# A change to a kernel

A Trainium2 kernel in raw Bass. Each change is traced through the code before it is run; then its result is given, and at the end why.

## The inputs

From the reference program:

~~~python
D_MODEL = 1024
BATCH = 1
SEQ = 128
DEPTH = 2
DEC_BATCH = 1
DEC_SEQ = 512
PAST_LEN = 128
GRID_W = 64
EPS = 1e-6
ROPE_THETA = 10000.0
QBLOCK = 128
NEG_INF = -1e30
NA_HEADS = 6
NA_DH = 64
NA_WIN_R = 8
NA_WIN_C = 16
NA_QB = NA_WIN_C
NA_KB = 2 * NA_WIN_C
NA_WIDTH = NA_HEADS * NA_DH
POOL_WINDOWS = (2, 4, 8, 16)
POOL_G = 64
POOL_WIDTH = POOL_G * len(POOL_WINDOWS)
MLA_HEADS = 6
MLA_NOPE = 64
MLA_ROPE = 32
MLA_QK = MLA_NOPE + MLA_ROPE
MLA_V = 64
MLA_Q_RANK = 256
MLA_KV_RANK = 128
MLA_WIDTH = MLA_HEADS * MLA_V
MIX_WIDTH = NA_WIDTH + POOL_WIDTH + MLA_WIDTH
IN_SPLITS = (NA_WIDTH, NA_WIDTH, NA_WIDTH, POOL_WIDTH, MLA_Q_RANK, MLA_KV_RANK, MLA_ROPE)
IN_WIDTH = sum(IN_SPLITS)
PEER_HEADS = 8
PEER_NKEYS = 128
PEER_NEXP = PEER_NKEYS * PEER_NKEYS
PEER_DKEY = 128
PEER_TOPK = 16
PEER_TOK_BLOCK = 128
kernel_name = 'hybrid_flow_backbone_step'
~~~

The reference program's inputs, by name, type and shape:

~~~text
x_prompt: float32 [1, 128, 1024]
x_sample: float32 [1, 512, 1024]
c: float32 [1, 1024]
cache_nat_k: float32 [1, 2, 128, 6, 64]
cache_nat_v: float32 [1, 2, 128, 6, 64]
cache_mla_ckv: float32 [1, 2, 128, 128]
cache_mla_krope: float32 [1, 2, 128, 32]
c_ctx: float32 [1024]
w_mod: float32 [2, 1024, 6144]
b_mod: float32 [2, 6144]
norm1: float32 [2, 1024]
norm2: float32 [2, 1024]
w_in: float32 [2, 1024, 1824]
na_q_norm: float32 [2, 64]
na_k_norm: float32 [2, 64]
na_rel_bias: float32 [2, 6, 15, 31]
pool_w: float32 [2, 4, 64, 64]
pool_scale: float32 [2, 256]
mla_cq_norm: float32 [2, 256]
mla_ckv_norm: float32 [2, 128]
mla_w_uq: float32 [2, 256, 6, 96]
mla_w_ukv: float32 [2, 128, 6, 128]
mla_q_norm: float32 [2, 96]
mla_k_norm: float32 [2, 96]
w_out: float32 [2, 1024, 1024]
peer_wq: float32 [2, 1024, 1024]
peer_subkeys: float32 [2, 2, 128, 64]
peer_u: float32 [2, 16384, 1024]
peer_v: float32 [2, 16384, 1024]
~~~

## The kernel

This version passes the check below. Parts that the changes do not touch are left out, as marked.

~~~python
import numpy as np
import concourse.bass as bass
from concourse import mybir
from contextlib import ExitStack
P = 128
D = 1024
KC = D // P
LAYERS = 2
NB = 5
CTX = NB
NKB = NB + 1
GRID_W, ROWS, STRIP = 64, 8, 16
# ... lines 13 to 20 left out
QK, ROPE, KVR, QR = 96, 32, 128, 256
PH, NKEYS, TOPK = 8, 128, 16
NEXP = NKEYS * NKEYS
NEG = -1e30
RING = 8
# ... lines 26 to 40 left out
class Steps:
    def __init__(self, sem, steps):
        self.sem, self.no = sem, {step: i + 1 for i, step in enumerate(steps)}
    def at(self, step):
        return self.no[step]
class Buffers:
# ... lines 47 to 51 left out
    def before(self, use):
        i = self.no[use]
        return self.uses[i - self.n] if i >= self.n else None
    def turn(self, use):
# ... lines 56 to 62 left out
    def freed(self, use):
        return self.frees(use), self.turn(use)
# ... lines 65 to 72 left out
def build(nc, x_prompt, x_sample, c, c_ctx, cache_nat_k, cache_nat_v, cache_mla_ckv, cache_mla_krope,
# ... lines 74 to 76 left out
    f32, u32, i32 = mybir.dt.float32, mybir.dt.uint32, mybir.dt.int32
    ALU, ACT, AX = mybir.AluOpType, mybir.ActivationFunctionType, mybir.AxisListType
    with ExitStack() as ctx:
        def sb(name, free, dt=f32, parts=P):
            return ctx.enter_context(nc.sbuf_tensor(name, [parts, free], dt))
        sems = {}
        def sem(name):
            if name not in sems:
                sems[name] = ctx.enter_context(nc.semaphore(name))
            return sems[name]
        X = sb("x", NB * D)
        HO = sb("h_or_mixed", NB * D)
        WR = sb("weight_ring", SLOTS * KC * 512)
        QKN = sb("na_qk_or_gates", 3 * NB * P + 3 * NKB * P)
        PR = sb("mla_qkv_or_expert_rows", RING * D + PH * NB * P)
        SC = sb("scratch", 4608)
# ... lines 93 to 99 left out
        krope = sb("rope_keys", NKB * ROPE)
        sk_raw = sb("subkeys", P)
        skT = sb("subkeys_t", 2 * NKEYS)
        ident = sb("ident", P)
        mpp = sb("prompt_pooling", 4 * P)
        masks = sb("masks", 4 * SPAN)
        sct = sb("silu_cond", 2 * KC)
        AB = sb("mod_cols", 4 * 16)
        abt = sb("mod_tmp", 16)
        half = sb("minus_half", 8)
        stat = sb("stat_sums", 4 * 8)
        stp = sb("stat_biased", 4 * 8)
        rst = sb("stat_rstd", 4 * 8)
        nmax = sb("neg_max", 2)
        rsum = sb("row_sums", 2 * HEADS)
# ... lines 115 to 122 stand in the diff
        gel = sb("gelu_dots", 2 * TOPK)
        wgt = sb("expert_weights", 2 * TOPK)
        def xb(b):
            return X[:, b * D:(b + 1) * D]
        def hT(b, k):
            return HO[:, b * D + k * P:b * D + (k + 1) * P]
# ... lines 129 to 134 left out
        gate_row = QKN[:, 0:4 * D].rearrange("p (g c n) -> p g c n", g=2, c=2)
# ... lines 136 to 145 left out
        ring = PR[:, 0:RING * D].rearrange("p (s n) -> p s n", s=RING)
        pq_T = PR[:, RING * D:].rearrange("p (h t) -> p h t", h=PH)
        pool_in = SC[:, 0:NB * POOL_W].rearrange("p (b n) -> p b n", b=NB)
        sq = SC[:, 1280:1280 + 576]
        qnb = [SC[:, 1856 + 576 * i:1856 + 576 * (i + 1)] for i in range(2)]
        d_T = SC[0:POOL_G, 3008:3008 + 2 * NB * P].rearrange("p (g t) -> p g t", g=2)
        turned = SC[:, 3008:3008 + HEADS * ROPE].rearrange("p (h e) -> p h e", h=HEADS)
        prob = [SC[:, 640 * i:640 * (i + 1)] for i in range(2)]
        prob_T = [SC[:, 1280 + 640 * i:1280 + 640 * (i + 1)].rearrange("p (k q) -> p k q", k=5) for i in range(2)]
# ... lines 155 to 161 stand in the diff
                        ("flat", 16), ("nmx", 1), ("sum", 1), ("inv", 1)):
            tk[name] = SC[:, t_o:t_o + n]
            t_o += n
        w_uq = GB[:, 0:1152].rearrange("p (k n) -> p k n", k=2)
        w_ukv = GB[:, 1152:1920]
        ropes = GB[:, 1920:1920 + 256].rearrange("p (b s n) -> p b s n", b=4, s=2)
# ... lines 168 to 176 stand in the diff
        UNITS = NB * PH
        UROWS = 2 * TOPK
        NORMED = NB * 2
        PAIRS_NA = sum(1 for kind, b, h in items if kind == "na" and b)
# ... lines 181 to 218 left out
        def family(name, n):
            return [sem(f"{name}{i}") for i in range(n)]
        prods = Buffers(family("products_full", 2), family("products_free", 2), mm_uses)
# ... lines 222 to 259 left out
        gained = Steps(sem("gain_applied"), [k for k in qn_uses if k[0] != "D"])
# ... lines 261 to 264 left out
        values_ready, assembled = sem("mla_values_ready"), sem("keys_assembled")
        bias_added, mask_added = sem("bias_added"), sem("mask_added")
        maxima, inv_ready = sem("maxima_ready"), sem("inv_sums_ready")
        head_attended = sem("head_attended")
# ... lines 269 to 281 stand in the diff
            l, name = q // len(CHUNKS), CHUNKS[q % len(CHUNKS)][0]
            if name in "ABCDE":
                return prods.filled((name, l, NB - 1))
            if name[0] == "P":
# ... lines 286 to 296 left out
        def rows_scaled(key):
            k, l, b = key
            if k in ("n1", "n2"):
                return tokens_scaled.sem, tokens_scaled.at(key)
# ... lines 301 to 312 left out
        def _(sp):
            for b in range(NB):
                sp.dma_start(xb(b), x_prompt if b == 0 else x_sample[(b - 1) * P:b * P, :]).then_inc(x_in, 16)
            def weights(l, names):
                arrays = {"mod": w_mod, "in": w_in, "out": w_out, "q": peer_wq}
                for name, arr, first, n in CHUNKS:
# ... lines 319 to 323 left out
                    if arr == "pool":
                        dst, src = wr(q), t_pool[:, 8 * first:8 * first + 8, :]
                    else:
                        dst, src = wr(q, n), arrays[arr][l, :, first:first + n].rearrange("(k p) n -> p k n", p=P)
                    sp.dma_start(dst, src).then_inc(weights_in[q % SLOTS], 16)
            for l in range(LAYERS):
# ... lines 330 to 357 left out
                    sp.wait_ge(x_updated.sem, x_updated.at(("peer", l - 1, NB - 1)))
# ... lines 359 to 371 left out
                for h in range(HEADS):
                    for r in range(ROWS):
                        src = bass.AP(tensor=rel_bias.tensor,
# ... lines 375 to 379 left out
                sp.wait_ge(x_updated.sem, x_updated.at(("peer", LAYERS - 1, b)))
# ... lines 381 to 386 left out
        def _(pool):
# ... lines 388 to 392 left out
            g.affine_select(out=ident[:, :], in_=ident[:, :], compare_op=ALU.not_equal, fill=1.0,
                            base=0, pattern=[[-1, P]], channel_multiplier=1).then_inc(setup, 1)
# ... lines 395 to 408 left out
            def rope(key, done):
# ... lines 410 to 412 left out
                for s in range(2):
                    src = v.rearrange("p h (a s i) -> p h a s i", a=2, s=2)[:, :, :, 1 - s, :]
# ... lines 415 to 421 left out
                pool.wait_ge(rope_step, 5 * done - 1)
                g.tensor_tensor(v, v, cos, ALU.mult).then_inc(rope_step, 1)
                pool.wait_ge(rope_step, 5 * done)
                g.tensor_tensor(v, v, turned, ALU.add).then_inc(roped.sem, 1)
                pool.wait_ge(roped.sem, done)
            for l in range(LAYERS):
# ... lines 428 to 434 left out
                for b in range(NB + 1):
                    if b < NB:
                        rstd(("D", l, b), 1, 1.0 / QR, EPS)
                    if b >= 1:
                        rstd(("uq", l, b - 1), HEADS, 1.0, QK * EPS)
                        if b >= 2:
                            rope(("uq", l, b - 1), roped.at(("uq", l, b - 1)))
                for b in range(NKB + 1):
                    if b < NB:
                        rstd(("E", l, b), 1, 1.0 / KVR, EPS)
                    if b >= 1:
                        rstd(("ukv", l, b - 1), HEADS, 1.0 / QK, EPS)
                        if 1 <= b - 1 < NB:
                            rope(("ukv", l, b - 1), roped.at(("ukv", l, b - 1)))
                for b in range(NB):
                    rstd(("n2", l, b), 1, 1.0 / D, EPS)
                for b in range(NB):
                    with pool.Fori(0, PH // 2) as it:
                        for e in range(2):
# ... lines 454 to 461 stand in the diff
                                    ring[:, n % RING, :], None, peer_u if r < TOPK else peer_v,
                                    bass.IndirectOffsetOnAxis(ap=idx_st[:, k:k + 1], axis=0),
                                ).then_inc(row_in[n % RING], 16)
        @block.scalar
        def _(sc):
            a_ = nc.scalar
            def norm(k, l, b):
                key = (k, l, b)
                if xns.before(key):
                    kb, lb, bb = xns.before(key)
                    sc.wait_ge(*flips.filled((kb, lb, bb, 1)))
                if stats.before(key):
                    sc.wait_ge(rstd_ready.sem, rstd_ready.at(stats.before(key)))
                a_.activation(xn[xns.slot(key)], xb(b), ACT.Square,
                              accum_out=stat_cols(stat, key, 1)).then_inc(stats.fills(key), 1)
# ... lines 477 to 490 left out
            def square_sum(key, n, src):
                squares_free(key)
                sc.wait_ge(rstd_ready.sem, rstd_ready.at(stats.before(key)))
                sc.wait_ge(*prods.filled(key))
                a_.activation(sq[:, 0:n], src, ACT.Square,
                              accum_out=stat_cols(stat, key, 1)).then_inc(stats.fills(key), 1)
            for l in range(LAYERS):
# ... lines 498 to 503 left out
                            sc.wait_ge(x_updated.sem, x_updated.at(("peer", l - 1, NB - 1)))
# ... lines 505 to 540 left out
                for b in range(NB + 2):
                    if b < NB:
                        square_sum(("D", l, b), QR, bank(("D", l, b))[:, POOL_W:POOL_W + QR])
                    if 1 <= b <= NB:
# ... lines 545 to 550 left out
                        for j in range(2):
                            ins = a_.activation(lat_T[:, j, :], tbank(use)[:, j * P:(j + 1) * P], ACT.Copy,
                                                scale=cols[:, V_CQ + j:V_CQ + j + 1])
# ... lines 554 to 590 left out
                for i in range(ITEMS + 1):
                    if i < ITEMS:
# ... lines 593 to 597 left out
                        if i >= 2:
                            last = len(pt_parts(*items[i - 2][:2])) - 1
# ... lines 600 to 604 left out
                        a_.activation(prob[i % 2][:, 0:n], sp_(use)[:, :, :].rearrange("p a n -> p (a n)")[:, 0:n],
                                      ACT.Exp, bias=nmax[:, i % 2:i % 2 + 1],
                                      accum_out=rsum[:, rs:rs + 1]).then_inc(pairs.frees(use), 1)
# ... lines 608 to 617 left out
                def gates(which):
                    for j in range(2):
                        for cnd in range(2):
                            use = ("g", l, which, j, cnd)
                            sc.wait_ge(*prods.filled(use))
                            a_.activation(gate_row[:, which, cnd, j * 512:(j + 1) * 512], bank(use),
                                          ACT.Copy).then_inc(prods.frees(use), 1)
                gates(0)
                for b in range(NB + 1):
                    if b < NB:
# ... lines 628 to 630 left out
                        for part in range(2):
                            use = ("ot", l, b, part)
                            sc.wait_ge(*flips.filled(use))
                            a_.activation(o_T[ots.slot((l, b))][:, 4 * part:4 * part + 4, :],
                                          tbank(use).rearrange("p (k t) -> p k t", k=4),
                                          ACT.Copy).then_inc(flips.frees(use), 1)
                        sc.wait_ge(x_updated.sem, x_updated.at(("mixer", l, b, 1)))
# ... lines 638 to 644 left out
                for h in range(PH):
                    for part in range(2):
                        use = ("q", l, h, part)
                        lo, hi = (0, P) if part == 0 else (P, NB * P)
                        sc.wait_ge(*prods.filled(use))
                        a_.activation(pq_T[:, h, lo:hi], bank(use)[:, 0:hi - lo],
                                      ACT.Copy).then_inc(prods.frees(use), 1)
                def gate_exp(unit):
# ... lines 653 to 670 stand in the diff
            def heads(ap, n=HEADS):
                return ap.rearrange("p (h e) -> p h e", h=n)
            def mod_cols(l, k):
                use = ("mc", l, k)
# ... lines 675 to 677 left out
                def col(j):
                    return cols[:, j:j + KC].unsqueeze(2).broadcast_to([P, KC, 2])
                def two(ap):
                    return ap.rearrange("p (j c) -> p j c", c=2)
                v_.tensor_tensor(two(AB[:, a0 + 16:a0 + 32]), two(ps[:, 0:16]), col(V_BMOD + jsh), ALU.add)
                v_.tensor_tensor(two(abt[:, :]), two(ps[:, 16:32]), col(V_BMOD + jsh + KC),
                                 ALU.add).then_inc(flips.frees(use), 1)
                dve.wait_ge(*flips.freed(use))
                v_.scalar_tensor_tensor(out=two(AB[:, a0:a0 + 16]), in0=two(abt[:, :]), scalar=1.0,
                                        in1=col(g0), op0=ALU.add, op1=ALU.mult).then_inc(mod_ready, 1)
                dve.wait_ge(mod_ready, 2 * l + (1 if k == "n1" else 2))
            def norm(k, l, b):
                key = (k, l, b)
                dve.wait_ge(rstd_ready.sem, rstd_ready.at(key))
                v_.tensor_scalar(xn[xns.slot(key)], xb(b), stat_cols(rst, key, 1), None,
                                 ALU.mult).then_inc(tokens_scaled.sem, 1)
            def norm_evac(k, l, b):
# ... lines 695 to 697 left out
                for kk in range(4):
                    ga, sh = a0 + 2 * kk + cnd, a0 + 16 + 2 * kk + cnd
                    ins = v_.tensor_scalar(hT(b, kk), tbank(use)[:, kk * P:(kk + 1) * P],
                                           AB[:, ga:ga + 1], AB[:, sh:sh + 1], ALU.mult, ALU.add)
                ins.then_inc(flips.frees(use), 1)
            def head_sums(key, view):
                dve.wait_ge(squares.sem, squares.at(key))
                if stats.before(key):
                    dve.wait_ge(rstd_ready.sem, rstd_ready.at(stats.before(key)))
                v_.tensor_reduce(stat_cols(stat, key, HEADS), view, AX.X, ALU.add).then_inc(stats.fills(key), 1)
            def qn_free(key):
                if qns.before(key):
                    dve.wait_ge(*flips.filled(flipped(qns.before(key))))
            def per_head(key, dst, src, h0, n):
                r = stat_cols(rst, key, 8)[:, h0:h0 + n]
                return v_.tensor_tensor(dst, src, r.unsqueeze(2).broadcast_to(list(src.shape)), ALU.mult)
            def gain_mul(key, view, g0, n):
                g = gains[:, g0:g0 + n]
# ... lines 716 to 778 stand in the diff
                use = ("vec", l)
                dve.wait_ge(*flips.filled(use))
                v_.tensor_copy(cols[:, :], tbank(use)[:, 0:P]).then_inc(flips.frees(use), 1)
                if l == 0:
                    dve.wait_ge(*flips.freed(use))
                    dve.sem_inc(vec_cols, 1)
                use = ("subk", l)
                dve.wait_ge(*flips.filled(use))
                v_.tensor_copy(skT[0:64, 0:NKEYS], tbank(use)[0:64, 0:P])
                v_.tensor_copy(skT[64:P, NKEYS:], tbank(use)[64:P, 0:P]).then_inc(flips.frees(use), 1)
                dve.wait_ge(*flips.freed(("vec", l)))
# ... lines 790 to 796 left out
                for ch, g0 in (("A", G_NQ), ("B", G_NK)):
                    for b in range(NB):
# ... lines 799 to 804 left out
                        dve.wait_ge(rstd_ready.sem, rstd_ready.at(key))
                        per_head(key, rows_, heads(bank(key)[:, 0:WIDTH]), 0, HEADS).then_inc(prods.frees(key), 1)
                        dve.wait_ge(*prods.freed(key))
# ... lines 808 to 830 left out
                for b in range(NKB + 1):
# ... lines 832 to 842 left out
                    if b >= 1:
                        key, before = ("ukv", l, b - 1), qns.before(("ukv", l, b - 1))
# ... lines 845 to 872 left out
                for i in range(ITEMS + 3):
# ... lines 874 to 912 left out
                    if i >= 3 and items[i - 3][2] == HEADS - 1:
# ... lines 914 to 917 left out
                        v_.reciprocal(rinv[:, :], rsum[:, rs:rs + HEADS]).then_inc(inv_ready, 1)
                        dve.wait_ge(inv_ready, rss.no[rkey] + 1)
                        a0 = b * D + (0 if kind == "na" else WIDTH + POOL_W)
                        v_.tensor_tensor(heads(HO[:, a0:a0 + WIDTH]), heads(bank(use)[:, 0:WIDTH]),
                                         rinv[:, :].unsqueeze(2).broadcast_to([P, HEADS, DH]),
                                         ALU.mult).then_inc(prods.frees(use), 1)
                mod_cols(l, "n2")
                for b in range(NB + 1):
                    if b < NB:
                        for j in range(2):
                            use, step = ("o", l, b, j), ("mixer", l, b, j)
                            if b == 0:
                                dve.wait_ge(*prods.freed(("g", l, 0, j, 1)))
                            if j or b:
                                dve.wait_ge(x_updated.sem, x_updated.at(step) - 1)
                            dve.wait_ge(*prods.filled(use))
                            v_.tensor_tensor(gated, bank(use), gate_row[:, 0, min(b, 1), j * 512:(j + 1) * 512],
                                             ALU.mult).then_inc(prods.frees(use), 1)
                            xs = X[:, b * D + j * 512:b * D + (j + 1) * 512]
                            dve.wait_ge(*prods.freed(use))
                            v_.tensor_tensor(xs, xs, gated, ALU.add).then_inc(x_updated.sem, 1)
                        norm("n2", l, b)
                    if b >= 1:
# ... lines 941 to 1001 stand in the diff
            def prod_bank(use):
                if prods.before(use):
                    pe.wait_ge(*prods.freed(prods.before(use)))
                return bank(use)
            def flip_bank(use):
                if flips.before(use):
                    pe.wait_ge(*flips.freed(flips.before(use)))
                return tbank(use)
            def pair_banks(use):
                if pairs.before(use):
                    pe.wait_ge(*pairs.freed(pairs.before(use)))
# ... lines 1013 to 1019 left out
            def block_T(k, l, b):
                x_ = xn[xns.slot((k, l, b))]
                pe.wait_ge(tokens_scaled.sem, tokens_scaled.at((k, l, b)))
                for hf in range(2):
                    transposes((k, l, b, hf), [x_[:, (4 * hf + j) * P:(4 * hf + j + 1) * P] for j in range(4)])
            def heads_T(name, key):
                k, l, b = key
                if 1 <= b < NB:
                    pe.wait_ge(roped.sem, roped.at(key))
                else:
                    pe.wait_ge(gained.sem, gained.at(key))
# ... lines 1031 to 1033 left out
            def mod_columns(l, k, names):
                use = ("mc", l, k)
                dst = flip_bank(use)
                for j, name in enumerate(names):
# ... lines 1038 to 1040 left out
                    for g in range(4):
                        for kk in range(KC):
                            col = (4 * j + g) * 2
# ... lines 1044 to 1047 left out
            def gate_rows(l, which, names):
                for j, name in enumerate(names):
# ... lines 1050 to 1052 left out
                    for cnd in range(2):
                        use = ("g", l, which, j, cnd)
                        dst = prod_bank(use)
                        for g in range(4):
                            row = V_BMOD + (2 if which == 0 else 5) * KC + 4 * j + g
# ... lines 1058 to 1075 left out
            for l in range(LAYERS):
# ... lines 1077 to 1215 left out
                for b in range(NB + 1):
                    if b < NB:
                        if b == 0:
                            pe.wait_ge(*prods.freed(("pv", l, "na", NB - 1)))
                        for hf in range(2):
                            transposes(("ot", l, b, hf), [mixed(b, 4 * hf + j) for j in range(4)])
                        pe.wait_ge(*flips.freed(("ot", l, b, 0)))
                        pe.wait_ge(*flips.freed(("ot", l, b, 1)))
# ... lines 1224 to 1235 left out
                pe.wait_ge(*flips.freed(("n2", l, NB - 1, 0)))
                pe.wait_ge(*flips.freed(("n2", l, NB - 1, 1)))
                h_blocks = HO[:, :].rearrange("p (b k t) -> p b k t", b=NB, k=KC)
                for h in range(PH):
# ... lines 1240 to 1242 left out
                        pe.wait_ge(*chunk_in(q))
                    for part, (b0, b1) in enumerate(((0, 1), (1, NB))):
                        use = ("q", l, h, part)
                        dst = prod_bank(use)
                        for kk in range(KC):
# ... lines 1248 to 1270 stand in the diff
        out = np.zeros((len(POOLS), n, n), np.float32)
        for i, w in enumerate(POOLS):
            lo, hi = np.clip(t - w // 2, 0, n), np.clip(t + (w - w // 2), 0, n)
            inside = (t[:, None] >= lo[None]) & (t[:, None] < hi[None])
# ... lines 1275 to 1277 left out
    at = (np.arange(ROWS)[None, :, None] * GRID_W + np.arange(4)[:, None, None] * STRIP
          + np.arange(STRIP)[None, None, :]).reshape(-1)
    sample = pooling(n)[:, at][:, :, at]
    sample = sample.reshape(4, 4, P, n).transpose(2, 0, 1, 3).reshape(P, 16, n)
    prompt = pooling(P).transpose(1, 0, 2).reshape(P, 4 * P)
    inv = (10000.0 ** (-np.arange(0, ROPE // 2, 2, dtype=np.float32) / (ROPE // 2))).astype(np.float32)
    ang = [pos.astype(np.float32)[:, None] * inv for pos in (at // GRID_W, at % GRID_W)]
# ... lines 1285 to 1338 left out
~~~

## The check

Each version is built for the chip and then run in the instruction-level simulator with its race detector on. The run must end, and the outputs must be finite and agree with the reference within bounds. A version can fail by a data race, a semaphore race, a deadlock, NaN or inf, wrong values, a read of memory that it has not written, or a refusal by the build. The simulator fills memory that was never written with NaN and refuses most reads of bytes that still belong to an earlier tile.

## Change 1, to the kernel above

~~~diff
--- before.py
+++ after.py
@@ -115,8 +115,9 @@
         rinv = sb("inv_sums", HEADS)
         iota_i = sb("iota_i", 16, i32)
         iota = sb("iota", 16)
-        idx_all = sb("next_experts", PH * TOPK)
-        gate_all = sb("next_gates", PH * TOPK)
+        idx_next = sb("next_experts", 2 * TOPK)
+        gate_next = sb("next_gates", 2 * TOPK)
+        diags = sb("weight_diagonals", TOPK * P)
         idx_st = sb("experts", 2 * TOPK, u32)
         gate_st = sb("gates", 2 * TOPK)
         dots = sb("dots", 2 * TOPK)
@@ -155,7 +156,7 @@
         o_T = [SC[:, D * i:D * (i + 1)].rearrange("p (k t) -> p k t", k=KC) for i in range(2)]
         xn = [SC[:, 2048 + D * i:2048 + D * (i + 1)] for i in range(2)]
         gated = SC[:, 4096:4608]
-        junk = SC[:, 0:D]
+        block_sum = SC[:, 0:D]
         tk, t_o = {}, D
         for name, n in (("left", 256), ("cand", 256), ("left2", 256), ("hot", 512), ("sv", 32), ("si", 32),
                         ("sif", 32), ("tv", 16), ("tj", 16), ("ab", 32), ("abf", 32), ("pick", 32), ("ex", 16),
@@ -168,9 +169,12 @@
         bias = GB[:, :].rearrange("p (h r j) -> p h r j", h=HEADS, r=ROWS)
         def pp(name):
             return ctx.enter_context(nc.psum_tensor(name, [P, 2, 512], f32))
-        mm, pair, tt = pp("products"), [pp("scores0"), pp("scores1")], pp("transposes")
+        mm, pair0 = pp("products"), pp("scores0")
+        rest = ctx.enter_context(nc.psum_tensor("scores1_transposes", [P, 4, 512], f32))
+        pair, tt = [pair0, rest[:, 0:2, :]], rest[:, 2:4, :]
         tokens = mm[:, :, :].rearrange("p a n -> p (a n)")
-        acc = pair[0][:, :, :].rearrange("p a n -> p (a n)")
+        acc = pair0[:, :, :].rearrange("p a n -> p (a n)")
+        key_scores = rest[:, :, :].rearrange("p a n -> p (a n)")
         items = attention_items()
         ITEMS = len(items)
         CH = {(l, name): l * len(CHUNKS) + i for l in range(LAYERS) for i, (name, *_) in enumerate(CHUNKS)}
@@ -269,13 +273,14 @@
         x_updated = Steps(sem("x_updated"), [s for l in range(LAYERS) for s in
                                              [("mixer", l, b, j) for b in range(NB) for j in range(2)]
                                              + [("peer", l, b) for b in range(NB)]])
-        tokens_ready, peer_sums = sem("peer_tokens"), sem("peer_sums")
+        tokens_ready, sum_gated = sem("peer_tokens"), sem("peer_sum_gated")
         row_in = family("row_in", RING)
-        row_used, idx_ready = sem("rows_used"), sem("experts_ready")
-        gelu_ready = sem("gelu_ready")
+        u_used, v_used = sem("u_rows_used"), sem("v_rows_used")
+        idx_ready, gelu_ready, weights_ready = sem("experts_ready"), sem("gelu_ready"), sem("expert_weights_ready")
+        gates_staged, diag_ready, sum_copied = sem("gates_staged"), sem("diagonals_ready"), sem("peer_sum_copied")
         top_ready, gexp_ready = sem("top_ready"), sem("gate_exp_ready")
         topk_step, steps_allowed = sem("topk_step"), sem("steps_allowed")
-        score_full, score_free = family("peer_scores_full", 2), family("peer_scores_free", 2)
+        score_full, score_free = sem("peer_scores_full"), sem("peer_scores_free")
         def chunk_in(q):
             return weights_in[q % SLOTS], 16 * (q // SLOTS + 1)
         def chunk_used(q):
@@ -454,8 +459,13 @@
                             pool.wait_ge(idx_ready, it * 2 + (l * UNITS + b * PH + e + 1))
                             for r in range(UROWS):
                                 n = e * UROWS + r
-                                before = (l * UNITS + b * PH) * UROWS + n
-                                pool.wait_ge(row_used, it * (2 * UROWS) + (before + 1))
+                                rows_before = it * (2 * TOPK) + (l * UNITS + b * PH + e) * TOPK
+                                if r % UROWS < RING:
+                                    pool.wait_ge(v_used, rows_before + (r + 1))
+                                elif r < UROWS - RING:
+                                    pool.wait_ge(u_used, rows_before + (r - RING + 1))
+                                else:
+                                    pool.wait_ge(v_used, rows_before + (r - TOPK + 1))
                                 pool.sem_inc(sem("gathers_allowed"), 1)
                                 k = e * TOPK + r % TOPK
                                 g.indirect_dma_start(
@@ -653,18 +663,34 @@
                     sc.wait_ge(top_ready, unit)
                     a_.activation(tk["ex"], tk["tv"], ACT.Exp, bias=tk["nmx"],
                                   accum_out=tk["sum"]).then_inc(gexp_ready, 1)
-                with sc.Fori(0, PH // 2) as it:
+                def peer_pair(it, first_unit, ahead=True):
                     for e in range(2):
-                        gate_exp(it * 2 + (l * UNITS + e + 1))
+                        unit = it * 2 + (first_unit + e)
+                        sc.wait_ge(u_used, unit * TOPK + TOPK)
+                        a_.activation(gel[:, e * TOPK:(e + 1) * TOPK], dots[:, e * TOPK:(e + 1) * TOPK],
+                                      ACT.Gelu_apprx_tanh).then_inc(gelu_ready, 1)
+                        sc.wait_ge(v_used, unit * TOPK + RING)
+                        sc.wait_ge(weights_ready, unit + 1)
+                        for k in range(TOPK):
+                            w = e * TOPK + k
+                            a_.activation(diags[:, k * P:(k + 1) * P], ident[:, :], ACT.Copy,
+                                          scale=wgt[:, w:w + 1]).then_inc(diag_ready, 1)
+                        if ahead:
+                            gate_exp(unit + 3)
+                for unit in range(2):
+                    gate_exp(l * UNITS + unit + 1)
                 for b in range(NB):
-                    with sc.Fori(0, PH // 2) as it:
-                        for e in range(2):
-                            sc.wait_ge(row_used, it * (2 * UROWS) + (
-                                (l * UNITS + b * PH + e) * UROWS + TOPK + RING))
-                            a_.activation(gel[:, e * TOPK:(e + 1) * TOPK], dots[:, e * TOPK:(e + 1) * TOPK],
-                                          ACT.Gelu_apprx_tanh).then_inc(gelu_ready, 1)
-                            if b + 1 < NB:
-                                gate_exp(it * 2 + (l * UNITS + (b + 1) * PH + e + 1))
+                    if b + 1 < NB:
+                        with sc.Fori(0, PH // 2) as it:
+                            peer_pair(it, l * UNITS + b * PH)
+                    else:
+                        with sc.Fori(0, PH // 2 - 1) as it:
+                            peer_pair(it, l * UNITS + b * PH)
+                        peer_pair(PH // 2 - 1, l * UNITS + b * PH, ahead=False)
+                    if b:
+                        sc.wait_ge(x_updated.sem, x_updated.at(("peer", l, b - 1)))
+                    sc.wait_ge(v_used, (l * UNITS + (b + 1) * PH) * TOPK + RING)
+                    a_.activation(block_sum, acc, ACT.Copy).then_inc(sum_copied, 1)
         @block.vector
         def _(dve):
             v_ = nc.vector
@@ -716,63 +742,69 @@
                 if len(view.shape) == 3:
                     g = g.unsqueeze(1).broadcast_to(list(view.shape))
                 v_.tensor_tensor(view, view, g, ALU.mult).then_inc(gained.sem, 1)
-            STEPS = 26
-            steps = [0]
-            def topk_unit(e, layer, first_unit, turn, entry):
-                base = steps[0]
-                def T(ins):
+            STEPS = 15
+            def topk_unit(e, layer, unit, turn, head):
+                done = [0]
+                def step(ins, waited=True, fence=False):
                     ins.then_inc(topk_step, 1)
-                    steps[0] += 1
-                    dve.wait_ge(topk_step, turn * (2 * STEPS) + steps[0])
-                    dve.sem_inc(steps_allowed, 1)
-                dve.wait_ge(score_full[e], turn + (first_unit // 2 + 1))
+                    done[0] += 1
+                    if waited:
+                        dve.wait_ge(topk_step, unit * STEPS + done[0])
+                    if fence:
+                        dve.sem_inc(steps_allowed, 1)
+                dve.wait_ge(score_full, unit + 1)
                 dve.sem_inc(steps_allowed, 1)
+                src = [key_scores[:, bass.ds(head * (2 * NKEYS) + p * NKEYS, NKEYS)] for p in range(2)]
+                left = [tk["left"][:, p * NKEYS:(p + 1) * NKEYS] for p in range(2)]
+                sv = [tk["sv"][:, 16 * p:16 * p + 16] for p in range(2)]
+                si = [tk["si"].bitcast(u32)[:, 16 * p:16 * p + 16] for p in range(2)]
+                v_.max(sv[0][:, 0:8], src[0])
+                step(v_.max(sv[1][:, 0:8], src[1]), fence=True)
                 for p in range(2):
-                    src = pair[1][:, e, p * NKEYS:(p + 1) * NKEYS]
-                    left = tk["left"][:, p * NKEYS:(p + 1) * NKEYS]
-                    sv, si = tk["sv"][:, 16 * p:16 * p + 16], tk["si"].bitcast(u32)[:, 16 * p:16 * p + 16]
-                    T(v_.max(sv[:, 0:8], src))
-                    T(v_.max_index(si[:, 0:8], sv[:, 0:8], src))
-                    T(v_.match_replace(left, sv[:, 0:8], src, -3.0e38))
-                    T(v_.max(sv[:, 8:16], left))
-                    T(v_.max_index(si[:, 8:16], sv[:, 8:16], left))
-                v_.tensor_copy(tk["sif"], tk["si"].bitcast(u32)).then_inc(score_free[e], 1)
-                dve.wait_ge(score_free[e], turn + (first_unit // 2 + 1))
+                    v_.match_replace(left[p], sv[p][:, 0:8], src[p], -3.0e38)
+                v_.max_index(si[0][:, 0:8], sv[0][:, 0:8], src[0])
+                v_.max_index(si[1][:, 0:8], sv[1][:, 0:8], src[1]).then_inc(score_free, 1)
+                dve.wait_ge(score_free, unit + 1)
+                dve.sem_inc(steps_allowed, 1)
+                v_.max(sv[0][:, 8:16], left[0])
+                step(v_.max(sv[1][:, 8:16], left[1]), fence=True)
+                v_.max_index(si[0][:, 8:16], sv[0][:, 8:16], left[0])
+                v_.max_index(si[1][:, 8:16], sv[1][:, 8:16], left[1])
                 s0 = tk["sv"][:, 0:16].unsqueeze(2).broadcast_to([P, 16, 16])
                 s1 = tk["sv"][:, 16:32].unsqueeze(1).broadcast_to([P, 16, 16])
-                T(v_.tensor_tensor(tk["cand"].rearrange("p (a b) -> p a b", a=16), s0, s1, ALU.add))
+                step(v_.tensor_tensor(tk["cand"].rearrange("p (a b) -> p a b", a=16), s0, s1, ALU.add), fence=True)
                 tv, tj = tk["tv"], tk["tj"].bitcast(u32)
-                T(v_.max(tv[:, 0:8], tk["cand"]))
-                T(v_.max_index(tj[:, 0:8], tv[:, 0:8], tk["cand"]))
-                T(v_.match_replace(tk["left2"], tv[:, 0:8], tk["cand"], -3.0e38))
-                T(v_.max(tv[:, 8:16], tk["left2"]))
-                T(v_.max_index(tj[:, 8:16], tv[:, 8:16], tk["left2"]))
+                step(v_.max(tv[:, 0:8], tk["cand"]), fence=True)
+                v_.match_replace(tk["left2"], tv[:, 0:8], tk["cand"], -3.0e38)
+                v_.max_index(tj[:, 0:8], tv[:, 0:8], tk["cand"])
+                step(v_.tensor_copy(tk["sif"], tk["si"].bitcast(u32)), fence=True)
+                step(v_.max(tv[:, 8:16], tk["left2"]), fence=True)
+                v_.max_index(tj[:, 8:16], tv[:, 8:16], tk["left2"])
                 v_.tensor_scalar(tk["nmx"], tv[:, 0:1], -1.0, None, ALU.mult).then_inc(top_ready, 1)
+                dve.wait_ge(top_ready, unit + 1)
                 ab = tk["ab"].bitcast(u32)
-                T(v_.tensor_single_scalar(ab[:, 0:16], tj, 4, ALU.logical_shift_right))
-                T(v_.tensor_single_scalar(ab[:, 16:32], tj, 15, ALU.bitwise_and))
-                T(v_.tensor_copy(tk["abf"], ab))
+                v_.tensor_single_scalar(ab[:, 0:16], tj, 4, ALU.logical_shift_right)
+                step(v_.tensor_single_scalar(ab[:, 16:32], tj, 15, ALU.bitwise_and))
+                step(v_.tensor_copy(tk["abf"], ab))
                 hot3 = tk["hot"].rearrange("p (k a) -> p k a", a=16)
-                T(v_.tensor_tensor(hot3, tk["abf"].unsqueeze(2).broadcast_to([P, 32, 16]),
-                                   iota[:, :].unsqueeze(1).broadcast_to([P, 32, 16]), ALU.is_equal))
+                step(v_.tensor_tensor(hot3, tk["abf"].unsqueeze(2).broadcast_to([P, 32, 16]),
+                                      iota[:, :].unsqueeze(1).broadcast_to([P, 32, 16]), ALU.is_equal))
                 hot4 = tk["hot"].rearrange("p (s k a) -> p s k a", s=2, a=16)
                 nums = tk["sif"].rearrange("p (s a) -> p s a", s=2).unsqueeze(2).broadcast_to([P, 2, 16, 16])
-                T(v_.tensor_tensor(hot4, hot4, nums, ALU.mult))
-                T(v_.tensor_reduce(tk["pick"], hot3, AX.X, ALU.add))
-                T(v_.scalar_tensor_tensor(out=tk["flat"], in0=tk["pick"][:, 0:16], scalar=float(NKEYS),
-                                          in1=tk["pick"][:, 16:32], op0=ALU.mult, op1=ALU.add))
-                T(v_.tensor_scalar(idx_all[:, bass.ds(entry * TOPK, TOPK)], tk["flat"], float(layer * NEXP), None,
-                                   ALU.add))
-                dve.wait_ge(gexp_ready, turn * 2 + (first_unit + e + 1))
-                T(v_.reciprocal(tk["inv"], tk["sum"]))
-                T(v_.tensor_scalar(gate_all[:, bass.ds(entry * TOPK, TOPK)], tk["ex"], tk["inv"], None, ALU.mult))
-                assert steps[0] - base == STEPS
-            def stage(e, entry, unit):
-                v_.tensor_copy(gate_st[:, e * TOPK:(e + 1) * TOPK],
-                               gate_all[:, bass.ds(entry * TOPK, TOPK)]).then_inc(sem("gates_staged"), 1)
-                v_.tensor_copy(idx_st[:, e * TOPK:(e + 1) * TOPK],
-                               idx_all[:, bass.ds(entry * TOPK, TOPK)]).then_inc(idx_ready, 1)
-                dve.wait_ge(sem("gates_staged"), unit)
+                step(v_.tensor_tensor(hot4, hot4, nums, ALU.mult))
+                step(v_.tensor_reduce(tk["pick"], hot3, AX.X, ALU.add))
+                step(v_.scalar_tensor_tensor(out=tk["flat"], in0=tk["pick"][:, 0:16], scalar=float(NKEYS),
+                                             in1=tk["pick"][:, 16:32], op0=ALU.mult, op1=ALU.add))
+                step(v_.tensor_scalar(idx_next[:, e * TOPK:(e + 1) * TOPK], tk["flat"], float(layer * NEXP), None,
+                                      ALU.add), waited=False)
+                dve.wait_ge(gexp_ready, unit + 1)
+                step(v_.reciprocal(tk["inv"], tk["sum"]))
+                step(v_.tensor_scalar(gate_next[:, e * TOPK:(e + 1) * TOPK], tk["ex"], tk["inv"], None, ALU.mult))
+                assert done[0] == STEPS, done
+            def stage(e, unit):
+                mine = slice(e * TOPK, (e + 1) * TOPK)
+                v_.tensor_copy(gate_st[:, mine], gate_next[:, mine]).then_inc(gates_staged, 1)
+                v_.tensor_copy(idx_st[:, mine], idx_next[:, mine]).then_inc(idx_ready, 1)
             for l in range(LAYERS):
                 if l == 0:
                     dve.wait_ge(setup, SET_UP)
@@ -941,61 +973,50 @@
                         norm_evac("n2", l, b - 1)
                 u0 = l * UNITS
                 if l == 0:
-                    dve.sem_inc(row_used, RING)
+                    dve.sem_inc(v_used, RING)
                 dve.wait_ge(*prods.filled(("q", l, PH - 1, 1)))
-                with dve.Fori(0, PH // 2) as it:
+                topk_unit(0, l, u0, 0, 0)
+                stage(0, u0)
+                topk_unit(1, l, u0 + 1, 0, 1)
+                def peer_pair(it, b, last=False):
                     for e in range(2):
-                        topk_unit(e, l, u0, it, it * 2 + e)
-                steps[0] += 2 * STEPS * (PH // 2 - 1)
-                stage(0, 0, u0 + 1)
+                        unit = it * 2 + (u0 + b * PH + e)
+                        for k in range(TOPK):
+                            n = e * UROWS + k
+                            dve.wait_ge(row_in[n % RING], unit * (16 * UROWS // RING) + 16 * (k // RING + 1))
+                            row, col = ring[:, n % RING, :], e * TOPK + k
+                            v_.tensor_tensor_reduce(out=row, in0=row, in1=tokens, scale=1.0, scalar=0.0,
+                                                    op0=ALU.mult, op1=ALU.add,
+                                                    accum_out=dots[:, col:col + 1]).then_inc(u_used, 1)
+                            if k == 5 and not (last and e == 1):
+                                dve.wait_ge(v_used, unit * TOPK + RING)
+                                stage(1 - e, unit + 1)
+                        mine = slice(e * TOPK, (e + 1) * TOPK)
+                        dve.wait_ge(gates_staged, unit + 1)
+                        dve.wait_ge(gelu_ready, unit + 1)
+                        v_.tensor_tensor(wgt[:, mine], gel[:, mine], gate_st[:, mine],
+                                         ALU.mult).then_inc(weights_ready, 1)
+                        if not last:
+                            topk_unit(e, l, unit + 2, it, (it * 2 + (e + 2)) % PH)
+                def finish(b):
+                    dve.wait_ge(sum_copied, l * NB + b + 1)
+                    v_.tensor_tensor(block_sum, block_sum, gate_row[:, 1, min(b, 1), :], ALU.mult).then_inc(sum_gated, 1)
+                    dve.wait_ge(sum_gated, l * NB + b + 1)
+                    v_.tensor_tensor(xb(b), xb(b), block_sum, ALU.add).then_inc(x_updated.sem, 1)
+                    dve.wait_ge(x_updated.sem, x_updated.at(("peer", l, b)))
                 dve.wait_ge(*prods.freed(("g", l, 1, 1, 1)))
                 for b in range(NB):
-                    v_.memset(acc, 0.0).then_inc(peer_sums, 1)
-                    dve.wait_ge(peer_sums, 2 * (l * NB + b) + 1)
                     dve.wait_ge(tokens_ready, l * NB + b + 1)
-                    r0 = (u0 + b * PH) * UROWS + RING
-                    def peer_pair(it, last=False):
-                        for e in range(2):
-                            unit = u0 + b * PH + e
-                            if not (last and e == 1):
-                                stage(1 - e, (it * 2 + (e + 1)) % PH, it * 2 + (unit + 2))
-                            for r in range(UROWS):
-                                n = e * UROWS + r
-                                slot_uses = (u0 + b * PH) * UROWS // RING + n // RING
-                                dve.wait_ge(row_in[n % RING], it * (16 * 2 * UROWS // RING) + 16 * (slot_uses + 1))
-                                if r == TOPK:
-                                    dve.wait_ge(gelu_ready, it * 2 + (unit + 1))
-                                    mine = slice(e * TOPK, (e + 1) * TOPK)
-                                    v_.tensor_tensor(wgt[:, mine], gel[:, mine], gate_st[:, mine],
-                                                     ALU.mult).then_inc(sem("expert_weights"), 1)
-                                    dve.wait_ge(sem("expert_weights"), it * 2 + (unit + 1))
-                                dve.wait_ge(row_used, it * (2 * UROWS) + (r0 + n))
-                                row = ring[:, n % RING, :]
-                                k = e * TOPK + r % TOPK
-                                if r < TOPK:
-                                    ins = v_.tensor_tensor_reduce(out=junk, in0=row, in1=tokens, scale=1.0,
-                                                                  scalar=0.0, op0=ALU.mult, op1=ALU.add,
-                                                                  accum_out=dots[:, k:k + 1])
-                                else:
-                                    ins = v_.scalar_tensor_tensor(out=acc, in0=row, scalar=wgt[:, k:k + 1], in1=acc,
-                                                                  op0=ALU.mult, op1=ALU.add)
-                                ins.then_inc(row_used, 1)
-                                if r == TOPK - 1 and b + 1 < NB:
-                                    topk_unit(e, l, unit - e + PH, it, it * 2 + e)
                     if b + 1 < NB:
                         with dve.Fori(0, PH // 2) as it:
-                            peer_pair(it)
+                            peer_pair(it, b)
                     else:
                         with dve.Fori(0, PH // 2 - 1) as it:
-                            peer_pair(it)
-                        peer_pair(PH // 2 - 1, last=True)
-                    if b + 1 < NB:
-                        steps[0] += 2 * STEPS * (PH // 2 - 1)
-                    dve.wait_ge(row_used, (u0 + (b + 1) * PH) * UROWS + RING)
-                    v_.tensor_tensor(junk, acc, gate_row[:, 1, min(b, 1), :], ALU.mult).then_inc(peer_sums, 1)
-                    dve.wait_ge(peer_sums, 2 * (l * NB + b) + 2)
-                    v_.tensor_tensor(xb(b), xb(b), junk, ALU.add).then_inc(x_updated.sem, 1)
-                    dve.wait_ge(x_updated.sem, x_updated.at(("peer", l, b)))
+                            peer_pair(it, b)
+                        peer_pair(PH // 2 - 1, b, last=True)
+                    if b:
+                        finish(b - 1)
+                finish(NB - 1)
         @block.tensor
         def _(pe):
             t_ = nc.tensor
@@ -1248,23 +1269,47 @@
                             ins = t_.matmul(dst[:, 0:(b1 - b0) * P], w[:, kk, (h % 4) * P:(h % 4 + 1) * P],
                                             h_blocks[:, b0:b1, kk, :], start=kk == 0, stop=kk == KC - 1)
                         ins.then_inc(prods.fills(use), 1)
-                for b in range(NB):
+                def peer_scores(b):
                     for h in range(PH):
-                        unit = l * UNITS + b * PH + h
                         if b == 0:
                             pe.wait_ge(*prods.freed(("q", l, h, 1)))
-                        if unit >= 2:
-                            pe.wait_ge(score_free[h % 2], unit // 2)
-                        t_.matmul(pair[1][:, h % 2, 0:2 * NKEYS], pq_T[:, h, b * P:(b + 1) * P], skT[:, :],
-                                  start=True, stop=True).then_inc(score_full[h % 2], 1)
-                    if b == 0:
-                        pe.wait_ge(*prods.freed(("q", l, PH - 1, 0)))
-                        pe.wait_ge(*prods.freed(("q", l, PH - 1, 1)))
-                    else:
-                        pe.wait_ge(row_used, (l * UNITS + b * PH - 1) * UROWS + TOPK + RING)
+                        t_.matmul(key_scores[:, h * 2 * NKEYS:(h + 1) * 2 * NKEYS], pq_T[:, h, b * P:(b + 1) * P],
+                                  skT[:, :], start=True, stop=True).then_inc(score_full, 1)
+                def peer_tokens(b):
                     for k in range(KC):
                         ins = t_.transpose(mm[:, k // 4, (k % 4) * P:(k % 4 + 1) * P], hT(b, k), ident[:, :])
                     ins.then_inc(tokens_ready, 1)
+                def v_rows(unit, e, last=False):
+                    for k in range(TOPK):
+                        n = e * UROWS + TOPK + k
+                        pe.wait_ge(diag_ready, unit * TOPK + (k + 1))
+                        pe.wait_ge(row_in[n % RING], unit * (16 * UROWS // RING) + 16 * ((TOPK + k) // RING + 1))
+                        for hf in range(2):
+                            ins = t_.matmul(acc[:, hf * 512:(hf + 1) * 512], diags[:, k * P:(k + 1) * P],
+                                            ring[:, n % RING, hf * 512:(hf + 1) * 512], start=False,
+                                            stop=last and k == TOPK - 1)
+                        ins.then_inc(v_used, 1)
+                peer_scores(0)
+                pe.wait_ge(*prods.freed(("q", l, PH - 1, 0)))
+                peer_tokens(0)
+                for b in range(NB):
+                    u0 = l * UNITS + b * PH
+                    if l or b:
+                        pe.wait_ge(sum_copied, l * NB + b)
+                    for hf in range(2):
+                        t_.matmul(acc[:, hf * 512:(hf + 1) * 512], skT[0:P // 2, NKEYS:2 * NKEYS],
+                                  gate_row[0:P // 2, 1, 0, 0:512], start=True, stop=False)
+                    with pe.Fori(0, PH // 2 - 1) as it:
+                        for e in range(2):
+                            v_rows(it * 2 + (u0 + e), e)
+                    if b + 1 < NB:
+                        pe.wait_ge(score_free, u0 + PH)
+                        peer_scores(b + 1)
+                    v_rows(u0 + PH - 2, 0)
+                    if b + 1 < NB:
+                        pe.wait_ge(u_used, (u0 + PH) * TOPK)
+                        peer_tokens(b + 1)
+                    v_rows(u0 + PH - 1, 1, last=True)
 def _tables():
     def pooling(n):
         t = np.arange(n)
~~~

### Trace

1. Hunks in order.
- SBUF: `idx_all`, `gate_all` become `idx_next`, `gate_next` (32 columns each); `diags` (2048 fp32) is new.
- `junk` becomes `block_sum`, still `SC[:, 0:D]`.
- PSUM: `rest` (4 banks) holds `pair[1]`, `tt` and `key_scores`; `acc` stays on `pair0`.
- Semaphores: `row_used` splits into `u_used`, `v_used`; new `weights_ready`, `gates_staged`, `diag_ready`, `sum_copied`, `sum_gated`; single `score_full`, `score_free`.
- Pool: three-way wait before each gather.
- ACT: Gelu, 16 diagonal copies, `gate_exp(unit + 3)`, copy of `acc`.
- DVE: `topk_unit` with 15 steps, `stage`, u-row dots in place, `finish`.
- PE: `peer_scores`, `peer_tokens`, zeroing matmuls, `v_rows`.

2. Space and operands. PSUM is 2+2+4 = 8 banks. SBUF grows by 8192 bytes less 768; the total cannot be formed, as lines 93 to 99 are left out. Each score matmul writes 256 columns at h·256, inside one bank. Each v matmul writes 512 columns, one bank. The dots take `row` from SBUF and `tokens` from PSUM, a single PSUM input. `wgt[:, w:w + 1]` is a [128,1] scale. Whether the builder accepts `bass.ds` with a loop-valued `head` on a PSUM input is not printed.

3. Do the ring counts agree? UNITS = 40, UROWS = 32, RING = 8. A unit uses each slot 4 times, 64 counts, which matches `unit * (16 * UROWS // RING)`; u rows wait +16, +32, v rows +48, +64. `v_used` = 8 + v rows done, and `rows_before` = 16·unit.
- r < 8 waits `v_used` ≥ 16u+r+1, so 16(u−1)+r+9 rows: v row r+8 of unit u−1, the slot's last user. Unit 0 passes on the initial 8.
- r = 8..23 waits `u_used` ≥ 16u+r−7: u row r−8.
- r = 24..31 waits `v_used` ≥ 16u+r−15. For r = 24, u = 0 that is 9: v row 0 (r = 16, slot 0).
Unit 79 follows the same arithmetic. Each slot has one gather in flight.

4. Is `idx_st` overwritten under a gather? `stage(1 - e, unit + 1)` replaces unit u−1's half after `v_used` ≥ 16u+8, when all v rows of u−1 are multiplied; each of those waited on its `row_in`. `idx_ready` counts 40 stages a layer: `stage(0, u0)`, then all but the last unit. `idx_next[e]` is staged during unit u+1 for unit u+2, written at the end of unit u; later waited steps on `topk_step` cover the `waited=False` write. `gate_st` is read behind `gates_staged` ≥ u+1.

5. Step count and same-engine reads in `topk_unit`. The `step` calls number 15: two key maxima, `cand`, `tv[0:8]`, `sif`, `tv[8:16]`, `ab`, `abf`, `is_equal`, mult, reduce, `flat`, `idx_next`, reciprocal, `gate_next`. `left` is written before the `score_free` wait, `si[8:16]` before the `cand` step, `left2` before the `sif` step, `tj[8:16]` before the `top_ready` wait, `ab[0:16]` before the `ab` step. Each read sits behind a wait on a later instruction of the same strict-FIFO queue. Forty calls a layer (2 + 38) keep `unit * STEPS` exact. ACT's `gate_exp(unit + 3)` waits `top_ready` ≥ u+3, which is topk of unit u+2; DVE waits `gexp_ready` before `tv` is rewritten.

6. `diags`, `dots`, `gel`, `wgt`. ACT rewrites `diags` after `v_used` ≥ 16u+8, all of unit u−1's matmuls. PE reads diagonal k behind `diag_ready` ≥ 16u+k+1. Gelu waits `u_used` ≥ 16u+16. `wgt[e]` is rewritten at unit u+2; DVE's `gexp_ready` wait in topk(u+2) follows ACT's copies of unit u. For units 38 and 39 the `gelu_ready` wait follows them as well.

7. Accumulator. The zeroing matmul uses `skT[0:64, NKEYS:]`, outside the two printed copies; its writer is left out. The passing score matmul reads all of `skT` and needs zeros there. `start=True` on 128 output partitions clears and sets both banks; the v matmuls add. Re-zeroing waits `sum_copied` ≥ 5l+b, and ACT copies `acc` after `v_used` shows the block's last row. `gate_row[:, 1, 0, 0:512]` is written by ACT in `gates(1)`. For l = 0, b = 0 no printed wait stands directly before this read. The bank reuse through `prod_bank` or the `("q", l, h, 1)` frees would order it if the gate uses precede them; those lines are left out.

8. `block_sum`. ACT writes it for block b after `x_updated` at ("peer", l, b−1), the add that last read it. DVE reads behind `sum_copied` and `sum_gated`. `finish(b - 1)` runs after block b's loop, and ACT reaches the copy only after block b's units, so these two waits form no cycle.

9. Deadlock at a block edge? `peer_scores(1)` waits `score_free` ≥ 8, given in topk(7) at the end of DVE's unit 5, before PE needs unit 6. topk(8), at the end of unit 6, waits `score_full` ≥ 9, given by the first matmul of `peer_scores(1)`. `peer_tokens(1)` waits `u_used` ≥ 128; unit 7's gathers need `v_used` from unit 6, which PE has already issued. Unit 8's gathers need unit 7's v rows, which follow `peer_tokens`. All of these resolve.

10. Do PE writes and DVE reads meet in one bank of `key_scores`? Head h occupies columns 256h to 256h+255, so heads 0 and 1 share bank 0 of `rest`, heads 2 and 3 bank 1, and so on. `peer_scores` issues eight matmuls, each `.then_inc(score_full, 1)`. For b = 0 each is preceded by `pe.wait_ge(*prods.freed(("q", l, h, 1)))`. DVE's `topk_unit(0, l, u0, 0, 0)` waits only `score_full` ≥ 1, then runs `v_.max(sv[0][:, 0:8], src[0])` on columns 0..127 of bank 0. The matmul for h = 1 writes columns 256..511 of the same bank on all 128 partitions. It waits on nothing from DVE, and DVE does not wait for count 2. The `prods.filled(("q", l, PH - 1, 1))` wait precedes both and orders neither. The old code gave `pair[1][:, h % 2]` a bank per head parity, guarded by `score_free[h % 2]`; that guard is gone. The Trainium skill, page "PSUM — Partial Sum Buffer", states that a TensorE write and a VectorE read in one bank and quadrant collide even at disjoint columns, with wrong reads and status 1004. The pair is unordered on every schedule.

11. The same gap returns at each block edge: topk(8) waits `score_full` ≥ 9 while h = 1 of block 1 is unordered against it. Unit 2 (head 2, count 3, bank 1) is covered, since `gexp_ready` and the v-row chain come later; for b = 0 it waits on ACT copies that follow PE's issue only loosely, which is secondary. `start=True` on h = 1 clears bits only, so head 0's data survives.

12. Weighing. The counts of steps 3 to 9 close, and no cycle appears. A build refusal from SBUF space or the register offset rests on unseen lines. The missing order in step 10 is printed and certain, and is met at the first top-k of layer 0, ahead of any output comparison. In time the h = 1 matmul may finish before DVE's read starts, which leaves some chance that it goes unreported. The forecast is a PSUM bank conflict on bank 0 of `rest`, reported as a data race.

Verdict before the run: it fails with a data race (chance of passing: 22 in 100).

### Result

The version failed with a data race.

~~~text
PsumBankConflict: PSUM bank conflict (core 0): DVE READ(scores1_transposes) and the earlier PE WRITE(scores1_transposes) both use PSUM bank 4, partitions 0-31, and nothing orders them: the earlier instruction is PE instruction #1803 and engine DVE is only synchronized with PE instructions through #1802.
Prior Instruction I-14899 :  PE Matmult wait:S[products_free0]>=34 out=[dt.float32@scores1_transposes_set+256:[[2048, 128], [1, 256]]] in=[dt.float32@subkeys_t_set:[[256, 128], [1, 256]], dt.float32@mla_qkv_or_expert_rows_set+8832:[[13312, 128], [1, 128]]] start_tensor_calc=True stop_tensor_calc=True tile_size=(128, 128) tile_position=(0, 0)  update:S[peer_scores_full]++1
Current Instruction I-8143 : DVE Max out=[dt.float32@scratch_set+2304:[[4608, 128], [1, 8]]] in=[dt.float32@scores1_transposes_set:[[2048, 128], [1, 128]]] 
~~~

## Trying a fix

Step 10 found this fault, and step 11 its return at block edges. The earlier write is PE #1803, the head 1 matmul at column 256 of bank 4. DVE, synchronized through #1802, reads head 0 there. Waiting for both heads of a bank covers every pair.

~~~diff
--- before.py
+++ after.py
@@ -753,5 +753,5 @@
                     if fence:
                         dve.sem_inc(steps_allowed, 1)
-                dve.wait_ge(score_full, unit + 1)
+                dve.wait_ge(score_full, unit + (2 - e))
                 dve.sem_inc(steps_allowed, 1)
                 src = [key_scores[:, bass.ds(head * (2 * NKEYS) + p * NKEYS, NKEYS)] for p in range(2)]
~~~

With e equal to the parity of the unit, an even head waits for its own count and the next one, an odd head for its own; no later matmul of the block writes that bank. Rewriting still waits on `score_free`. In `peer_scores(1)` no wait stands between heads 0 and 1, and for b = 0 only ACT copies of q products do, so no cycle is added. A second hidden race, likely at the zeroing matmul or a layer edge, is the main risk; passing is more likely. Chance of passing: 77 in 100.

The patched version passed the check.

The run confirms the cure: it ends clean, though the patched version was not run on a chip. Only the needed order is added; an odd head's wait keeps its old value, and no part of the change is lost. What goes is the overlap of head 0's reads of the bank with head 1's matmul. "Rewriting still waits on `score_free`" is false for block 0 of layer 1, where `peer_scores(0)` has no such wait and PE's `diag_ready` waits give the order.

## Why change 1 failed

The rule is in the message and in the Trainium skill, page "PSUM — Partial Sum Buffer", which agree: two engines in one bank and quadrant need an order, even at disjoint columns.

Before the change, `pair[1][:, h % 2, ...]` gave each head parity its own bank, and `pe.wait_ge(score_free[h % 2], unit // 2)` held back the next write into it.

A chip would be harmed whenever the two overlap in time: the page reports status 1004 and wrong reads (not run).

The trace in hindsight. Step 10 decided it and named the reported pair. Step 1 calls `gates_staged` new, but the kernel before already used it as `sem("gates_staged")`. Step 11 is right that unit 2 is covered but wrong about why: it credits "`gexp_ready` and the v-row chain". Topk of unit 2 runs behind `dve.wait_ge(tokens_ready, l * NB + b + 1)`, incremented after all eight score matmuls. Its other claim, topk(8) at `score_full` ≥ 9, holds; no run reports it, and the patched version closes it by waiting for 10. Step 12's doubt is settled: the check reports missing order, though the write came earlier. Steps 2 and 7 rested on left-out lines; the build accepted the space and the `bass.ds` input, and the passing run reports nothing at the zeroing matmul.

To carry over. When several matmul outputs are packed into one PSUM bank, check that every write into that bank, in a quadrant that the reader touches, is ordered against the read, not only the write of the columns it reads. Either the read comes after the write or the write is held back until the read is done.
